# A change to a kernel

A Trainium2 kernel in Tile for eight cores. Each change is traced through the code before it is run; then its result is given, and at the end why.

## The inputs

From the reference program:

~~~python
D_MODEL = 2048
BATCH = 1
SEQ = 256
DEPTH = 1
GRID_W = 64
CTX_LEN = 256
GLA_HEADS = 8
GLA_DK = 64
GLA_DV = 128
GLA_RANK = 16
GLA_TAU = 16.0
GLA_CHUNK = 64
DIFF_HEADS = 8
DIFF_DQK = 64
DIFF_DV = 128
D_FF = 5632
CONV_W = 3
Q_BLOCK = 128
ROPE_THETA = 10000.0
EPS = 1e-6
GLA_QK = GLA_HEADS * GLA_DK
GLA_V = GLA_HEADS * GLA_DV
DIFF_QK = DIFF_HEADS * 2 * DIFF_DQK
DIFF_V = DIFF_HEADS * DIFF_DV
IN_SIZES = [GLA_QK, GLA_QK, GLA_V, GLA_V, GLA_RANK, GLA_RANK, DIFF_QK, DIFF_QK, DIFF_V]
D_IN = sum(IN_SIZES)
IN_OFFSETS = [int(v) for v in np.cumsum(IN_SIZES)[:-1]]
kernel_name = "hybrid_gla_diffattn_convffn_dit_block"
~~~

The reference program's inputs, by name, type and shape, before any split over the cores:

~~~text
x: bfloat16 [1, 256, 2048]
c: bfloat16 [1, 2048]
ctx: bfloat16 [1, 256, 2048]
c_ctx: bfloat16 [2048]
w_ada: bfloat16 [1, 2048, 12288]
b_ada: bfloat16 [1, 12288]
norm1_w: bfloat16 [1, 2048]
w_in: bfloat16 [1, 2048, 6176]
w_a_up_f: bfloat16 [1, 16, 512]
b_a_f: bfloat16 [1, 512]
w_a_up_b: bfloat16 [1, 16, 512]
b_a_b: bfloat16 [1, 512]
gla_onorm_w: bfloat16 [1, 128]
diff_qnorm_w: bfloat16 [1, 64]
diff_knorm_w: bfloat16 [1, 64]
lambda_q1: bfloat16 [1, 64]
lambda_k1: bfloat16 [1, 64]
lambda_q2: bfloat16 [1, 64]
lambda_k2: bfloat16 [1, 64]
diff_onorm_w: bfloat16 [1, 128]
w_proj_gla: bfloat16 [1, 1024, 2048]
w_proj_diff: bfloat16 [1, 1024, 2048]
w_gate: bfloat16 [1, 2048, 4096]
b_gate: bfloat16 [1, 4096]
w_out: bfloat16 [1, 2048, 2048]
norm2_w: bfloat16 [1, 2048]
w_up: bfloat16 [1, 2048, 11264]
conv_w: bfloat16 [1, 3, 11264]
conv_b: bfloat16 [1, 11264]
w_down: bfloat16 [1, 5632, 2048]
~~~

## The kernel

This version passes the check below.

~~~python
import math
import numpy as np
import concourse.bass as bass
from concourse import mybir
bf = mybir.dt.bfloat16
f32 = mybir.dt.float32
f16 = mybir.dt.float16
AF = mybir.ActivationFunctionType
OP = mybir.AluOpType
AX = mybir.AxisListType
EPS = 1e-6
D = 2048
LN8 = math.log(0.125)
UP, WG, WP, WO, WIA, WIB, XT, LO, HX, HC, ADA, QK = 0, 45056, 61440, 69632, 77824, 94208, 103424, 119808, 136192, 144448, 152704, 169088
U2 = 32768
def input_shard_spec():
    return {}
def _consts():
    import ml_dtypes
    bfl = ml_dtypes.bfloat16
    ident = np.eye(128, dtype=np.float32)
    rot = np.zeros((128, 128), np.float32)
    for m in range(128):
        if m % 32 < 16:
            rot[m + 16, m] = -1.0
        else:
            rot[m - 16, m] = 1.0
    inv = 10000.0 ** (-np.arange(16, dtype=np.float64) / 16)
    pos = np.arange(256)
    ang = np.zeros((128, 256))
    for p in range(128):
        d = p % 64
        t = (pos // 64) if d < 32 else (pos % 64)
        ang[p] = t * inv[d % 16]
    cf = np.concatenate([rot, np.cos(ang), np.sin(ang)], axis=1).astype(np.float16)
    blk = np.zeros((128, 128), np.float32)
    blk[:64, :64] = 1
    blk[64:, 64:] = 1
    cb = np.concatenate([ident, blk], axis=1).astype(bfl)
    return cf, cb
def kernel(tc, ins, outs):
    nc = tc.nc
    G = [list(range(8))]
    pid = nc.partition_id()
    V, S, P, T = nc.vector, nc.scalar, nc.gpsimd, nc.tensor
    cf_np, cb_np = _consts()
    cf_d = nc.inline_tensor(cf_np, name="cst_f16")
    cb_d = nc.inline_tensor(cb_np, name="cst_bf16")
    from contextlib import ExitStack
    es = ExitStack()
    big = es.enter_context(tc.sbuf_pool(name="big", bufs=1))
    psp = es.enter_context(tc.psum_pool(name="ps", bufs=1))
    sm = es.enter_context(tc.sbuf_pool(name="sm", bufs=1))
    def B(name, shape, dt, off):
        return big.tile(shape, dt, name=name, offset=off)
    def t(name, shape, dt):
        return sm.tile(shape, dt, name=name)
    NB = {"p": 2, "a": 2, "g": 2, "t": 1, "f": 1}
    def ps(name, shape, dt=f32, tag="a"):
        return psp.tile(shape, dt, name=name, tag=tag, bufs=NB[tag])
    def act(out, in_, func, **kw):
        S.activation(out, in_, func, **kw)
    def inv1p(out, in_):
        act(out, in_, AF.Ln, bias=1.0)
        act(out, out, AF.Exp, scale=-1.0)
    def rms_(out, in_, n):
        act(out, in_, AF.Ln, scale=1.0 / n, bias=epsT[0:in_.shape[0], :])
        return S.activation(out, out, AF.Exp, scale=-0.5)
    S.preload_act_table_set("natural_log_exp_and_others")
    dq_ = nc.sync
    wdep = mybir.DependencyInfo(mybir.DependencyClass.Sync, mybir.DependencyReason.DATA)
    ndep = mybir.DependencyInfo(mybir.DependencyClass.NoSync, mybir.DependencyReason.DATA)
    chain = []
    def order_after(inst, prev):
        tc.add_manual_dep(inst.ins, prev.ins.name, ndep, reason="issue order on one engine")
    def wload(out, in_, win=3, after=None):
        i_ = dq_.dma_start(out=out, in_=in_).ins
        if after is not None:
            tc.add_manual_dep(i_, after.name, wdep, reason="keep the queues free for an exchange")
        elif len(chain) >= win:
            tc.add_manual_dep(i_, chain[-win].name, wdep, reason="bound the number of weight loads in flight")
        chain.append(i_)
    xs = B("xs", [64, D], bf, HX)
    dq_.dma_start(out=xs[0:32, :], in_=ins["ctx"][0, bass.ds(pid * 32, 32), :])
    dq_.dma_start(out=xs[32:64, :], in_=ins["x"][0, bass.ds(pid * 32, 32), :])
    identb_t = t("identb", [128, 256], bf)
    S.dma_start(out=identb_t[:], in_=cb_d[:, 0:256])
    identb, blkb = identb_t[:, 0:128], identb_t[:, 128:256]
    svc = t("svc", [32, 128], bf)
    S.dma_start(out=svc[0:16, :], in_=ins["c"][0, :].rearrange("(r q) -> r q", q=128))
    S.dma_start(out=svc[16:32, :], in_=ins["c_ctx"][:].rearrange("(r q) -> r q", q=128))
    sv0 = t("sv0", [16, 128], bf)
    S.dma_start(out=sv0[0:12, :], in_=ins["b_ada"][0].rearrange("(j m) -> j m", j=6)[:, bass.ds(pid * 256, 256)].rearrange("j (r q) -> j r q", q=128))
    S.dma_start(out=sv0[12:14, :], in_=ins["norm1_w"][0, bass.ds(pid * 256, 256)].rearrange("(r q) -> r q", q=128))
    for rr, nm in ((14, "diff_knorm_w"), (15, "diff_qnorm_w")):
        P.dma_start(out=sv0[rr:rr + 1, :].rearrange("p (a b) -> p a b", a=2), in_=ins[nm][0:1, :].unsqueeze(1).to_broadcast([1, 2, 64]))
    epsT = t("epsT", [128, 1], f32)
    P.memset(epsT[:], EPS)
    onesb_t = t("onesb", [128, 128], bf)
    P.memset(onesb_t[:], 1.0)
    onesf_t = t("onesf", [128, 128], f32)
    P.memset(onesf_t[:], 1.0)
    onesb, onesf = onesb_t[:], onesf_t[:]
    wadav = ins["w_ada"][0].rearrange("(k p) n -> p k n", p=128)
    ada0 = B("ada0", [128, 16, 2, 256], bf, ADA)
    for kq in range(2):
        for j in range(2):
            wload(ada0[:, kq * 8:kq * 8 + 8, j, :], wadav[:, kq * 8:kq * 8 + 8, bass.ds(j * 2048 + pid * 256, 256)], win=4)
    winv = ins["w_in"][0].rearrange("(k p) n -> p k n", p=128)
    wiB = B("wiB", [128, 16, 288], bf, WIB)
    wiA = B("wiA", [128, 16, 512], bf, WIA)
    cb = t("cb", [128, 1024], bf)
    cf = t("cf", [128, 128 + 512], f16)
    def load_wa(j, base):
        for hk in range(2):
            wload(wiA[:, hk * 8:hk * 8 + 8, j * 128:j * 128 + 128], winv[:, hk * 8:hk * 8 + 8, bass.ds(base + pid * 128, 128)])
    wload(wiA[:, 0:8, 128:256], winv[:, 0:8, bass.ds(3104 + 1024 + pid * 128, 128)], win=8)
    sv = t("sv", [128, 128], bf)
    V.memset(sv[:], 0.0)
    sv2 = t("sv2", [128, 128], bf)
    V.memset(sv2[:], 0.0)
    R_BADA, R_N1, R_N2, R_BG, R_BA, R_GON, R_DON, R_QN, R_KN = 0, 12, 14, 16, 20, 21, 22, 15, 14
    R_CB, R_CW, R_CBT, R_CWT = 0, 10, 40, 41
    cps = ps("cps", [128, 32], bf, tag="t")
    T.transpose(cps[:, 0:32], svc[:], identb[0:32, 0:32])
    cT = t("cT", [128, 32], f32)
    ce = t("ce", [128, 32], f32)
    V.tensor_copy(out=cT[:], in_=cps[:])
    cea = S.activation(ce[:], cT[:], AF.Exp, scale=-1.0)
    V.tensor_scalar(ce[:], ce[:], 1.0, None, OP.add)
    V.reciprocal(ce[:], ce[:])
    V.tensor_mul(cT[:, 0:32], cT[:, 0:32], ce[:])
    c4 = t("c4", [128, 16, 4], bf)
    for i in range(2):
        V.tensor_copy(out=c4[:, :, 2 * i], in_=cT[:, 16 * i:16 * i + 16])
        c4i = V.tensor_sub(c4[:, :, 2 * i + 1], cT[:, 16 * i:16 * i + 16], c4[:, :, 2 * i])
    sqj = B("sqj", [64, D], bf, HX + 4096)
    ssx = t("ssx", [64, 1], f32)
    act(sqj[:], xs[:], AF.Square, accum_out=ssx[:])
    rst = t("rst", [64, 1], f32)
    order_after(cea, rms_(rst[:], ssx[:], D))
    dgr = t("dgr", [64, 64], f16)
    V.tensor_scalar(dgr[:], identb[0:64, 0:64], rst[:], None, OP.mult)
    xTm = B("xTm", [128, 2, 16, 32], f16, HC + 1024)
    xtp = [ps("xtp", [128, 8, 64]) for i in range(2)]
    for k in range(16):
        xtl = T.matmul(xtp[k // 8][:, k % 8, :], lhsT=xs[:, k * 128:k * 128 + 128], rhs=dgr[:], start=True, stop=True)
    for i in range(2):
        x_ = (V.tensor_copy if i == 0 else S.copy)(out=xTm[:, 1, i * 8:i * 8 + 8, :], in_=xtp[i][:, :, 32:64])
        if i == 0:
            xtc = x_
    xT = [B(f"xT{i}", [128, 8, 16, 32], f16, XT + 8192 * i) for i in range(2)]
    AB = t("AB", [128, 8, 2, 2, 2], f32)
    cps0 = ps("cps0", [128, 16], bf, tag="f")
    order_after(T.transpose(cps0[:], sv0[:], identb[0:16, 0:16]), xtl)
    svt0_ = t("svt0", [128, 16], f32)
    svt0 = svt0_[:]
    order_after(V.tensor_copy(out=svt0, in_=cps0[:]), xtc)
    nb0 = t("nb0", [128, 2], f32)
    V.tensor_scalar(nb0[:], svt0[:, 2:4], 1.0, None, OP.add)
    ev, mms = [], []
    def ada_mm(w, cols, n, name, tag="t"):
        p_ = ps(name, [128, 2, n], tag=tag)
        for h in range(2):
            for k in range(16):
                mms.append(T.matmul(p_[:, h, :], lhsT=w[:, k, h * 128:h * 128 + 128], rhs=c4[:, k, cols], start=(k == 0), stop=(k == 15)))
        return ada_ev(p_, n, name)
    def ada_ev(p_, n, name):
        s_ = t(name + "s", [128, 2, n], f32)
        if n == 2:
            i_ = V.tensor_copy(out=s_[:], in_=p_[:])
            order_after(i_, mgi)
        else:
            for h in range(2):
                i_ = V.tensor_copy(out=s_[:, h, :], in_=p_[h][:])
        ev.append(i_.ins)
        return s_
    a0p = [[ps(f"a0_{j}", [128, 4], tag="p"), ps(f"a0_{j}", [128, 4], tag="tf"[j])] for j in range(2)]
    for kq in range(2):
        for j in range(2):
            for h in range(2):
                for k in range(kq * 8, kq * 8 + 8):
                    mms.append(T.matmul(a0p[j][h][:], lhsT=ada0[:, k, j, h * 128:h * 128 + 128], rhs=c4[:, k, :], start=(k == 0), stop=(k == 15)))
    ABm = t("ABm", [128, 2, 2, 2], f32)
    for j in range(2):
        s_ = ada_ev(a0p[j], 4, f"a0_{j}")
        s4 = s_[:].rearrange("p h (c l) -> p c h l", l=2)
        o_ = ABm[:, 1 - j, :, :]
        V.tensor_add(o_, s4[:, :, :, 0], s4[:, :, :, 1])
        V.tensor_add(o_, o_, (nb0[:] if j == 1 else svt0[:, 0:2]).unsqueeze(1).to_broadcast([128, 2, 2]))
    abm = V.tensor_mul(ABm[:, 0, :, :], ABm[:, 0, :, :], svt0[:, 12:14].unsqueeze(1).to_broadcast([128, 2, 2]))
    wload(wiA[:, 8:16, 128:256], winv[:, 8:16, bass.ds(3104 + 1024 + pid * 128, 128)], after=abm.ins)
    wload(wiB[:, :, 64:128], winv[:, :, bass.ds(512 + pid * 64, 64)], after=abm.ins)
    wload(wiB[:, :, 128:160], winv[:, :, 3072:3104], after=abm.ins)
    cs = ExitStack()
    c = cs.enter_context(tc.collective(replica_groups=G, shared_outs=[xT[0][:], xT[1][:], AB[:]], sems=3))
    sx, sab, sc_ = c.sems
    ix = c.remote_dma_broadcast_einops(xT[1][:].rearrange("p r k t -> p r (k t)"), xTm[:, 1, :, :].rearrange("p k t -> p (k t)"), remote_sem=sx, repeat="R p f -> S p R f")
    iab = c.remote_dma_broadcast_einops(AB[:].rearrange("p r a c h -> p r (a c h)"), ABm[:].rearrange("p a c h -> p (a c h)"), remote_sem=sab, repeat="R p f -> S p R f")
    c.wait_inc(sx, ix, acquire=[xT[1][:]])
    c.wait_inc(sab, iab, acquire=[AB[:]])
    msk = cb[:]
    q = dq_
    q.dma_start(out=sv[R_N2:R_N2 + 2, :], in_=ins["norm2_w"][0, bass.ds(pid * 256, 256)].rearrange("(r q) -> r q", q=128))
    q.dma_start(out=sv[R_BG:R_BG + 4, :], in_=ins["b_gate"][0].rearrange("(j m) -> j m", j=2)[:, bass.ds(pid * 256, 256)].rearrange("j (r q) -> j r q", q=128))
    for i, nm in enumerate(("b_a_f", "b_a_b")):
        q.dma_start(out=sv[R_BA:R_BA + 1, 64 * i:64 * i + 64], in_=ins[nm][0:1, bass.ds(pid * 64, 64)])
    for rr, nm in ((R_GON, "gla_onorm_w"), (R_DON, "diff_onorm_w")):
        q.dma_start(out=sv[rr:rr + 1, :], in_=ins[nm][0:1, :])
    Wa = t("Wa", [128, 128], bf)
    V.memset(Wa[:], 0.0)
    q.dma_start(out=Wa[64:80, 0:64], in_=ins["w_a_up_f"][0, :, bass.ds(pid * 64, 64)])
    q.dma_start(out=Wa[80:96, 64:128], in_=ins["w_a_up_b"][0, :, bass.ds(pid * 64, 64)])
    load_wa(0, 3104)
    tc.add_manual_dep(dq_.dma_start(out=cf[:], in_=cf_d[:, :]).ins, abm.ins.name, wdep, reason="keep the queues free for an exchange")
    wload(wiB[:, :, 0:64], winv[:, :, bass.ds(pid * 64, 64)])
    load_wa(3, 1024)
    load_wa(2, 3104 + 2048)
    rotf, cosT, sinT = cf[:, 0:128], cf[:, 128:384], cf[:, 384:640]
    lamb = t("lamb", [128, 4, 64], bf)
    for i, nm in enumerate(("lambda_q1", "lambda_q2", "lambda_k1", "lambda_k2")):
        q.dma_start(out=lamb[:, i, :], in_=ins[nm][0, :].partition_broadcast(128))
    wload(wiB[:, :, 160:288], winv[:, :, bass.ds(2048 + pid * 128, 128)])
    adaj = {}
    def load_ada(j, off, after=None):
        adaj[j] = B(f"ada{j}", [128, 16, 256], bf, off)
        for hk in range(2):
            wload(adaj[j][:, hk * 8:hk * 8 + 8, :], wadav[:, hk * 8:hk * 8 + 8, bass.ds(j * 2048 + pid * 256, 256)], after=after)
    load_ada(2, ADA)
    load_ada(4, ADA + 8192)
    wg = B("wg", [128, 16, 512], bf, WG)
    wgv = ins["w_gate"][0].rearrange("(k p) n -> p k n", p=128)
    for g in range(2):
        for hk in range(2):
            wload(wg[:, hk * 8:hk * 8 + 8, g * 256:g * 256 + 256], wgv[:, hk * 8:hk * 8 + 8, bass.ds(g * 2048 + pid * 256, 256)])
    xo = t("xo", [128, 2, 256], bf)
    dq_.dma_start(out=xo[:], in_=ins["x"][0].rearrange("(a p) n -> p a n", p=128)[:, :, bass.ds(pid * 256, 256)])
    wp = B("wp", [128, 2, 8, 256], bf, WP)
    for i, nm in enumerate(("w_proj_gla", "w_proj_diff")):
        wload(wp[:, i, :, :], ins[nm][0].rearrange("(k p) n -> p k n", p=128)[:, :, bass.ds(pid * 256, 256)])
    wo = B("wo", [128, 16, 256], bf, WO)
    wov = ins["w_out"][0].rearrange("(k p) n -> p k n", p=128)
    for hk in range(2):
        wload(wo[:, hk * 8:hk * 8 + 8, :], wov[:, hk * 8:hk * 8 + 8, bass.ds(pid * 256, 256)])
    upv = ins["w_up"][0].rearrange("(k p) n -> p k n", p=128)
    up = {}
    def load_up(part, g, hk, after=None, k0=0, k1=8):
        for d_, src, w_ in ((((0, 416, 288),), ((704, 5632 + 352, 352),)), (((288, 0, 416),), ((1056, 5632, 352),)))[part][g]:
            if hk not in up:
                up[hk] = B(f"up{hk}", [128, 8, 1408], bf, UP + 22528 * hk)
            wload(up[hk][:, k0:k1, d_:d_ + w_], upv[:, hk * 8 + k0:hk * 8 + k1, bass.ds(src + pid * 704, w_)], after=after)
    load_up(0, 0, 0)
    qt = B("qt", [128, 8, 256], bf, QK)
    kt = B("kt", [128, 8, 256], bf, QK + 4096)
    P.memset(qt[:], 0.0)
    P.memset(kt[:], 0.0)
    def warm(n, prev, rhs, tag="f"):
        w_ = ps("warm", [128, 512], tag=tag)
        for _ in range(n):
            i_ = T.matmul(w_[:], lhsT=identb, rhs=rhs, start=True, stop=True)
            order_after(i_, prev)
            prev = i_
        return prev
    qt0 = qt[:, 0:2, :].rearrange("p a b -> p (a b)")
    warm(8, mms[-1], qt0)
    hx = B("hx", [128, 16, 256], f16, HX)
    hc = B("hc", [128, 16, 256], f16, HC)
    last_hi = None
    for ci, h_ in ((0, hx), (1, hc)):
        for k in range(16):
            a_ = AB[:, k // 2, 0, ci, k % 2:k % 2 + 1]
            b_ = AB[:, k // 2, 1, ci, k % 2:k % 2 + 1]
            o_ = h_[:, k, :].rearrange("p (r t) -> p r t", t=32)
            i_ = xT[1 - ci][:, :, k, :]
            if k % 3 != 2:
                last_hi = V.tensor_scalar(o_, i_, a_, b_, OP.mult, OP.add)
            else:
                la_ = S.activation(o_, i_, AF.Identity, scale=a_, bias=b_)
                if ci == 0 and k == 2:
                    for i in range(2):
                        order_after(S.copy(out=xTm[:, 0, i * 8:i * 8 + 8, :], in_=xtp[i][:, :, 0:32]), la_)
        if ci == 0:
            first_hi = last_hi
            ic = c.remote_dma_broadcast_einops(xT[0][:].rearrange("p r k t -> p r (k t)"), xTm[:, 0, :, :].rearrange("p k t -> p (k t)"), remote_sem=sc_, repeat="R p f -> S p R f")
            c.wait_inc(sc_, ic, acquire=[xT[0][:]])
    cs.close()
    def group(name, w, c0, m, ci, tag="p"):
        p_ = ps(name, [128, 256], tag=tag)
        h_ = (hx, hc)[ci]
        for k in range(16):
            i_ = T.matmul(p_[0:m, :], lhsT=w[:, k, c0:c0 + m], rhs=h_[:, k, :], start=(k == 0), stop=(k == 15))
            if k == 0 and 0 < len(gmm) < 6:
                order_after(i_, gmm[-1])
        gmm.append(i_)
        return p_
    gmm = []
    kr = B("kr", [128, 512], f16, LO)
    qr = B("qr", [128, 256], f16, LO + 1024)
    def qk_norm(n, p_, wcol, out):
        sq = B(f"sq{n}", [128, 256], bf, LO + 1536 + 512 * n)
        act(sq[:], p_[:], AF.Square)
        sp = ps("nsp", [128, 256], tag="f")
        T.matmul(sp[:], lhsT=blkb, rhs=sq[:], start=True, stop=True)
        rq = B(f"rq{n}", [128, 256], f32, LO + 3072 + 1024 * n)
        rms_(rq[:], sp[:], 64)
        V.scalar_tensor_tensor(out=out, in0=p_[:], scalar=svt0[:, wcol:wcol + 1], in1=rq[:], op0=OP.mult, op1=OP.mult)
    ropes = []
    def rope(n, src, out):
        rp_ = ps("rotp", [128, 256], tag="f")
        order_after(T.matmul(rp_[:], lhsT=rotf, rhs=src, start=True, stop=True), gmm[-1])
        t1 = B(f"t1{n}", [128, 256], f32, LO + 6144 + 1024 * n)
        t2 = B(f"t2{n}", [128, 256], f32, LO + 8192 + 1024 * n)
        (P if n == 0 else V).tensor_tensor(out=t1[:], in0=src, in1=cosT, op=OP.mult)
        V.tensor_tensor(out=t2[:], in0=rp_[:], in1=sinT, op=OP.mult)
        ropes.append(V.tensor_add(out, t1[:], t2[:]))
    p_dk = group("dk", wiA, 128, 128, 0, "a")
    msk3 = cb[:].rearrange("p (n f) -> p n f", n=8)
    P.memset(msk3[:, 0:7, :], 1.0)
    for n in range(1, 7):
        z = 128 >> n
        b3 = msk3[:, n, :].rearrange("p (b f) -> p b f", f=z)
        P.affine_select(out=b3, in_=b3, compare_op=OP.is_ge, fill=0.0, base=0, pattern=[[-z, 128 // z], [0, z]], channel_multiplier=1)
        P.affine_select(out=b3, in_=b3, compare_op=OP.is_ge, fill=0.0, base=z - 1, pattern=[[z, 128 // z], [0, z]], channel_multiplier=-1)
    P.tensor_scalar(msk3[:, 7, :], identb, 0.25, None, OP.mult)
    svp = ps("svp", [128, 128], bf, tag="t")
    order_after(T.transpose(svp[:], sv[:], identb), gmm[-1])
    svt = t("svt", [128, 128], f32)
    order_after(V.tensor_copy(out=svt[:], in_=svp[:]), first_hi)
    dw = t("dw", [128, 1], f32)
    V.tensor_scalar(dw[:], svt[:, R_DON:R_DON + 1], 0.8, None, OP.mult)
    kn = B("kn", [128, 256], f16, LO + 10240)
    qn = B("qn", [128, 256], f16, LO + 10752)
    qk_norm(0, p_dk, R_KN, kn[:])
    warm(4, gmm[-1], qt0, "g")
    p_k = group("gk", wiB, 64, 96, 0)
    gaT = B("gaT", [128, 2, 256], bf, U2 + 11264)
    S.copy(out=gaT[64:96, 1, :], in_=p_k[64:96, :])
    K2 = B("K2", [128, 256], bf, U2 + 10752)
    V.tensor_copy(out=K2[0:64, :], in_=p_k[0:64, :])
    S.copy(out=K2[64:128, ::-1], in_=p_k[0:64, :])
    warm(4, gmm[-1], qt0, "g")
    p_dkc = group("dkc", wiA, 128, 128, 1, "a")
    qk_norm(2, p_dkc, R_KN, kr[:, 0:256])
    rope(0, kn[:], kr[:, 256:512])
    p_kc = group("gkc", wiB, 64, 96, 1)
    S.copy(out=gaT[64:96, 0, :], in_=p_kc[64:96, :])
    K2c = t("K2c", [128, 256], bf)
    V.tensor_copy(out=K2c[0:64, :], in_=p_kc[0:64, :])
    S.copy(out=K2c[64:128, :], in_=p_kc[0:64, :])
    zp = ps("zp", [128, 2, 256], tag="g")
    for g in (1, 0):
        T.matmul(zp[0:64, g, :], lhsT=Wa[64:96, 0:64], rhs=gaT[64:96, g, :], start=True, stop=True)
        T.matmul(zp[64:128, g, :], lhsT=Wa[64:96, 64:128], rhs=gaT[64:96, g, ::-1], start=True, stop=True)
    p_dq = group("dq", wiA, 0, 128, 0, "a")
    qk_norm(1, p_dq, R_QN, qn[:])
    rope(1, qn[:], qr[:])
    p_q = group("gq", wiB, 0, 64, 0)
    Q2 = B("Q2", [128, 256], bf, U2 + 10240)
    V.tensor_copy(out=Q2[0:64, :], in_=p_q[0:64, :])
    S.copy(out=Q2[64:128, ::-1], in_=p_q[0:64, :])
    lp = t("lp", [128, 2, 64], f32)
    order_after(V.tensor_mul(lp[:], lamb[:, 0:2, :], lamb[:, 2:4, :]), ropes[-1])
    le = t("le", [128, 2], f32)
    V.tensor_reduce(out=le[:], in_=lp[:], axis=AX.X, op=OP.add)
    act(le[:], le[:], AF.Exp)
    nlam = t("nlam", [128, 1], f32)
    V.tensor_sub(nlam[:], le[:, 1:2], le[:, 0:1])
    V.tensor_scalar(nlam[:], nlam[:], -0.2, None, OP.add)
    Pm = B("Pm", [128, 2, 2, 512], bf, 144448)
    aT = B("aT", [128, 4, 256], bf, 150592)
    for i in range(2):
        sums = t(f"sums{i}", [128, 2], f32)
        for m in range(2):
            sp = ps("sp", [128, 512])
            T.matmul(sp[:], lhsT=qr[m * 64:m * 64 + 64, i * 128:i * 128 + 128], rhs=kr[m * 64:m * 64 + 64, :], start=True, stop=True)
            mx = t(f"mx{i}{m}", [128, 1], f32)
            V.reduce_max(out=mx[:], in_=sp[:], axis=AX.X)
            V.tensor_scalar(mx[:], mx[:], -0.125, None, OP.mult)
            act(Pm[:, i, m, :], sp[:], AF.Exp, scale=0.125, bias=mx[:], accum_out=sums[:, m:m + 1])
        rc = t(f"rc{i}", [128, 2], f32)
        V.reciprocal(rc[:], sums[:])
        V.tensor_mul(rc[:, 1:2], rc[:, 1:2], nlam[:])
        dgs = []
        for m in range(2):
            d_ = B(f"dgs{i}{m}", [128, 128], bf, HC + 4096 + 256 * (2 * i + m))
            V.tensor_scalar(d_[:], identb, rc[:, m:m + 1], None, OP.mult)
            dgs.append(d_)
        ap_ = ps("ap_", [128, 4, 128])
        for n in range(4):
            for m in range(2):
                T.matmul(ap_[:, n, :], lhsT=Pm[:, i, m, n * 128:n * 128 + 128], rhs=dgs[m][:], start=(m == 0), stop=(m == 1))
        S.copy(out=aT[:, :, i * 128:i * 128 + 128], in_=ap_[:])
    ba = svt[:, R_BA:R_BA + 1]
    az = B("az", [128, 2, 256], f32, 32768)
    mz = B("mz", [128, 2, 256], f32, 34816)
    beta = t("beta", [128, 2, 256], f32)
    act(az[:], zp[:], AF.Abs, bias=ba)
    V.tensor_scalar(mz[:], zp[:], ba, 0.0, OP.add, OP.min)
    act(az[:], az[:], AF.Exp, scale=-1.0)
    act(az[:], az[:], AF.Ln, bias=1.0)
    for g in (0, 1):
        V.tensor_tensor_scan(beta[:, g, :], mz[:, g, :], az[:, g, :], 0.0, OP.add, OP.subtract)
    bc, bx = beta[:, 0, :], beta[:, 1, :]
    bend = t("bend", [128, 1], f32)
    V.tensor_scalar(bend[:], bc[:, 255:256], 1.0 / 16, None, OP.mult)
    Fc = t("Fc", [128, 256], bf)
    act(Fc[0:64, :], bc[0:64, :], AF.Exp, scale=-1.0 / 16, bias=bend[0:64, :])
    act(Fc[64:128, ::-1], bc[64:128, :], AF.Exp, scale=-1.0 / 16, bias=bend[64:128, :])
    kcT = t("kcT", [128, 256], bf)
    V.tensor_mul(kcT[:], K2c[:], Fc[:])
    kcp = ps("kcp", [128, 2, 128], bf, tag="t")
    for i in range(2):
        T.transpose(kcp[:, i, :], kcT[:, i * 128:i * 128 + 128], identb)
    kcs = t("kcs", [128, 2, 128], bf)
    V.tensor_copy(out=kcs[:], in_=kcp[:])
    lnc = t("lnc", [128, 1], f32)
    V.memset(lnc[:], LN8)
    E0 = t("E0", [128, 256], bf)
    act(E0[:], bx, AF.Exp, scale=1.0 / 16, bias=lnc[:])
    qxp = t("qxp", [128, 256], bf)
    V.tensor_mul(qxp[0:64, :], Q2[0:64, :], E0[0:64, :])
    V.tensor_mul(qxp[64:128, ::-1], Q2[64:128, :], E0[64:128, :])
    Dl = B("Dl", [128, 8, 2, 128], f32, 103424)
    Fl = B("Fl", [128, 2, 8, 128], bf, 111616)
    for l in range(8):
        m = 128 >> l
        nb = 256 // (2 * m)
        src = bx.rearrange("p (n h m) -> p n h m", h=2, m=m)
        dst = Dl[:, l, :, :].rearrange("p h (n m) -> p n h m", m=m)
        for h in range(2):
            (V if l < 4 else P).tensor_tensor(out=dst[:, :, h, :], in0=src[:, :, h, :], in1=src[:, :, 1, 0:1].to_broadcast([128, nb, m]), op=OP.subtract)
    act(Fl[:, 0, :, :], Dl[:, :, 0, :], AF.Exp, scale=-1.0 / 16)
    act(Fl[:, 1, :, :], Dl[:, :, 1, :], AF.Exp, scale=1.0 / 16, bias=lnc[:])
    for l in range(8):
        m = 128 >> l
        def vw(a, h):
            return a.rearrange("p (n h m) -> p n h m", h=2, m=m)[:, :, h, :]
        for r0, st_ in ((0, 1), (64, -1)):
            V.tensor_tensor(out=vw(qt[r0:r0 + 64, l, ::st_], 1), in0=vw(Q2[r0:r0 + 64, :], 1),
                            in1=Fl[r0:r0 + 64, 1, l, :].rearrange("p (n m) -> p n m", m=m), op=OP.mult)
            (P if l < 4 else V).tensor_tensor(out=vw(kt[r0:r0 + 64, l, ::st_], 0), in0=vw(K2[r0:r0 + 64, :], 0),
                            in1=Fl[r0:r0 + 64, 0, l, :].rearrange("p (n m) -> p n m", m=m), op=OP.mult)
    yab = t("yab", [128, 2, 256], bf)
    def onorm(op_, name):
        osq = B(name + "sq", [128, 256], bf, U2 + (2048 if name == "d" else 2560))
        act(osq[:], op_[:], AF.Square)
        sp_ = ps(name + "sp", [128, 256], tag="a" if name == "d" else "g")
        T.matmul(sp_[:], lhsT=onesb, rhs=osq[:], start=True, stop=True)
        rr = B(name + "rr", [128, 256], f32, U2 + (0 if name == "d" else 1024))
        rms_(rr[:], sp_[:], 128)
        return rr
    vt = t("vt", [128, 4, 256], bf)
    for n in (0, 1, 2, 3):
        p_ = ps("v", [128, 256], tag="p")
        h_ = (hc, hx)[n // 2]
        for k in range(16):
            T.matmul(p_[:], lhsT=h_[:, k, (n % 2) * 128:(n % 2) * 128 + 128], rhs=wiA[:, k, 256:512], start=(k == 0), stop=(k == 15))
        S.copy(out=vt[:, n, :], in_=p_[:])
    dvt, gvt = vt[:, :, 0:128], vt[:, :, 128:256]
    stp = ps("stp", [128, 128], tag="g")
    for i in range(2):
        T.matmul(stp[:], lhsT=kcs[:, i, :], rhs=gvt[:, i, :], start=(i == 0), stop=(i == 1))
    st = t("st", [128, 128], bf)
    S.copy(out=st[:], in_=stp[:])
    Smm = B("Smm", [128, 2, 8, 128], bf, 115712)
    def rev(ap3, i):
        hi_ = 255 - i * 128
        lo_ = hi_ - 128
        return slice(hi_, lo_ if lo_ >= 0 else None, -1)
    for i in range(2):
        f_ = slice(i * 128, i * 128 + 128)
        b_ = rev(None, i)
        for hh in range(2):
            sc = ps("sc", [128, 4, 128], tag="g")
            for n in range(4):
                l = 1 + hh * 4 + n
                if l < 8:
                    T.matmul(sc[:, n, :], lhsT=kt[:, l, f_], rhs=qt[:, l, f_], start=True, stop=True)
                else:
                    T.matmul(sc[:, n, :], lhsT=K2[0:64, f_], rhs=Q2[0:64, f_], start=True, stop=True)
            V.tensor_tensor(out=Smm[:, i, hh * 4:hh * 4 + 4, :].rearrange("p a b -> p (a b)"), in0=sc[:].rearrange("p a b -> p (a b)"),
                            in1=msk[:, hh * 512:hh * 512 + 512], op=OP.mult)
    xc = ps("xc", [128, 2, 128], tag="g")
    T.matmul(xc[:, 0, :], lhsT=kt[:, 0, 0:128], rhs=qt[:, 0, 128:256], start=True, stop=True)
    T.matmul(xc[:, 1, :], lhsT=kt[:, 0, 128:256], rhs=qt[:, 0, 0:128], start=True, stop=True)
    Xc = t("Xc", [128, 2, 128], bf)
    S.copy(out=Xc[:], in_=xc[:])
    og = ps("og", [128, 256], tag="g")
    for i in range(2):
        f_ = slice(i * 128, i * 128 + 128)
        o_ = og[:, f_]
        T.matmul(o_, lhsT=st[:], rhs=qxp[:, f_], start=True, stop=False)
        T.matmul(o_, lhsT=gvt[:, 3 - i, :], rhs=Xc[:, 1 - i, :], start=False, stop=False)
        for l in range(8):
            T.matmul(o_, lhsT=gvt[:, 2 + i, :], rhs=Smm[:, i, l, :], start=False, stop=(l == 7))
    p_gr = group("gr", wiB, 160, 128, 0)
    egr = B("egr", [128, 256], f32, U2 + 5120)
    act(egr[:], p_gr[:], AF.Exp, scale=-1.0)
    inv1p(egr[:], egr[:])
    Gg = B("Gg", [128, 256], f32, U2 + 6144)
    V.tensor_mul(Gg[:], p_gr[:], egr[:])
    od = ps("od", [128, 256])
    for n in range(4):
        T.matmul(od[:], lhsT=dvt[:, n, :], rhs=aT[:, n, :], start=(n == 0), stop=(n == 3))
    rd = onorm(od, "d")
    yabd = V.scalar_tensor_tensor(out=yab[:, 1, :], in0=od[:], scalar=dw[:], in1=rd[:], op0=OP.mult, op1=OP.mult)
    rg = onorm(og, "g")
    V.tensor_mul(rg[:], rg[:], og[:])
    V.scalar_tensor_tensor(out=yab[:, 0, :], in0=rg[:], scalar=svt[:, R_GON:R_GON + 1], in1=Gg[:], op0=OP.mult, op1=OP.mult)
    gt = B("gt", [128, 4, 256], f32, 119872)
    for j in range(4):
        p_ = group(f"gate{j}", wg, j * 128, 128, 0, tag="p")
        nb_ = t(f"nb{j}", [128, 1], f32)
        V.tensor_scalar(nb_[:], svt[:, R_BG + j:R_BG + j + 1], -1.0, None, OP.mult)
        act(gt[:, j, :], p_[:], AF.Exp, scale=-1.0, bias=nb_[:])
        inv1p(gt[:, j, :], gt[:, j, :])
    load_up(0, 1, 0, after=yabd.ins)
    load_ada(3, HC, after=yabd.ins)
    cbv = ins["conv_b"][0].rearrange("(g m) -> g m", g=2)
    cwv = ins["conv_w"][0].rearrange("j (g m) -> (j g) m", g=2)
    for v_, r_, n in ((cbv, R_CB, 2), (cwv, R_CW, 6)):
        q.dma_start(out=sv2[r_:r_ + 2 * n, :], in_=v_[:, bass.ds(pid * 704 + 416, 256)].rearrange("a (r q) -> r a q", q=128))
        q.dma_start(out=sv2[r_ + 2 * n:r_ + 3 * n, 0:32], in_=v_[:, bass.ds(pid * 704 + 672, 32)])
        q.dma_start(out=sv2[r_ + 2 * n:r_ + 3 * n, 32:128], in_=v_[:, bass.ds(pid * 704, 96)])
        q.dma_start(out=sv2[r_ + 3 * n:r_ + 5 * n, :], in_=v_[:, bass.ds(pid * 704 + 96, 256)].rearrange("a (r q) -> r a q", q=128))
    for g in range(2):
        q.dma_start(out=sv2[R_CBT:R_CBT + 1, 64 * g:64 * g + 64], in_=ins["conv_b"][0:1, bass.ds(g * 5632 + pid * 704 + 352, 64)])
        q.dma_start(out=sv2[R_CWT:R_CWT + 3, 64 * g:64 * g + 64], in_=ins["conv_w"][0, :, bass.ds(g * 5632 + pid * 704 + 352, 64)])
    yall = [B(f"yall{i}", [128, 8, 256], bf, XT + 4096 * i) for i in range(2)]
    mall = [B(f"mall{h}", [128, 8, 256], bf, QK + 4096 * h) for h in range(2)]
    yg = [B(f"yg{h}", [128, 8, 258], bf, XT + 8192 + 4128 * h) for h in range(2)]
    s2all = t("s2all", [128, 8, 2], f32)
    cs = ExitStack()
    c = cs.enter_context(tc.collective(replica_groups=G, shared_outs=[d_[:] for d_ in (*yall, *mall, *yg, s2all)], sems=7))
    incs = [c.remote_dma_broadcast_einops(yall[i][:], yab[:, i, :], remote_sem=c.sems[i], repeat="R p f -> S p R f") for i in range(2)]
    for i in range(2):
        c.wait_inc(c.sems[i], incs[i], acquire=[yall[i][:]])
    mg = [B(f"mg{h}", [128, 256], bf, LO + 12288 + 512 * h) for h in range(2)]
    pj, lpj = {}, None
    for h in range(2):
        for ty in range(2):
            pj[ty, h] = ps("pj", [128, 256], tag="gp"[ty])
            for k in range(8):
                prev = lpj
                lpj = T.matmul(pj[ty, h][:], lhsT=wp[:, ty, k, h * 128:h * 128 + 128], rhs=yall[ty][:, k, :], start=(k == 0), stop=(k == 7))
                if prev is not None:
                    order_after(lpj, prev)
            mt = B(f"mt{ty}{h}", [128, 256], f32, LO + 8192 + 1024 * (ty * 2 + h))
            mti = V.tensor_mul(mt[:], pj[ty, h][:], gt[:, ty * 2 + h, :])
            pj[ty, h] = mt
        mgi = V.tensor_add(mg[h][:], pj[0, h][:], pj[1, h][:])
    ad = {}
    def ada_vec(j, tag="t"):
        s_ = ada_mm(adaj[j], slice(0, 2), 2, f"ad{j}", tag)
        ad[j] = t(f"adv{j}", [128, 2], f32)
        V.tensor_add(ad[j][:], s_[:, :, 0], s_[:, :, 1])
        V.tensor_add(ad[j][:], ad[j][:], svt0[:, 2 * j:2 * j + 2])
    m0 = len(mms)
    ada_vec(2)
    order_after(mms[m0], lpj)
    m0 = len(mms)
    ada_vec(4, "f")
    order_after(mms[m0], lpj)
    load_up(0, 0, 1, after=mti.ins)
    load_up(1, 0, 0, after=mti.ins, k1=4)
    A2 = t("A2", [128, 2], f32)
    V.scalar_tensor_tensor(out=A2[:], in0=ad[4][:], scalar=1.0, in1=svt[:, R_N2:R_N2 + 2], op0=OP.add, op1=OP.mult)
    xop = ps("xop", [128, 2, 256], bf)
    for h in range(2):
        for i in range(2):
            xl = T.transpose(xop[:, h, i * 128:i * 128 + 128], xo[:, i, h * 128:h * 128 + 128], identb)
            order_after(xl, lpj)
    xoT = t("xoT", [128, 2, 256], bf)
    S.copy(out=xoT[:], in_=xop[:])
    idf = t("idf", [128, 128], f32)
    P.tensor_copy(out=idf[:], in_=identb)
    incs = [c.remote_dma_broadcast_einops(mall[h][:], mg[h][:], remote_sem=c.sems[2 + h], repeat="R p f -> S p R f") for h in range(2)]
    for h in range(2):
        c.wait_inc(c.sems[2 + h], incs[h], acquire=[mall[h][:]])
    FT = HX
    xn = t("xn", [128, 2, 256], f32)
    yp = [t(f"yp{h}", [128, 258], bf) for h in range(2)]
    xsq = B("xsq", [128, 2, 256], bf, LO + 13312)
    m0 = len(mms)
    ada_vec(3)
    order_after(mms[m0], xl)
    wop = [ps("wop", [128, 256], tag="p") for h in range(2)]
    lwo = None
    for part, h, r0, r1 in ((0, 0, 0, 8), (0, 1, 0, 4), (1, 0, 0, 8), (0, 1, 4, 8), (1, 1, 0, 8)):
        for r_ in range(r0, r1):
            prev = lwo
            lwo = T.matmul(wop[h][:], lhsT=wo[:, 2 * r_ + part, h * 128:h * 128 + 128], rhs=mall[part][:, r_, :],
                           start=(part == 0 and r_ == 0), stop=(part == 1 and r_ == 7))
            if prev is not None:
                order_after(lwo, prev)
    ypi = []
    for h in range(2):
        V.scalar_tensor_tensor(out=xn[:, h, :], in0=wop[h][:], scalar=ad[2][:, h:h + 1], in1=xoT[:, h, :], op0=OP.mult, op1=OP.add)
        act(xsq[:, h, :], xn[:, h, :], AF.Square)
        V.tensor_copy(out=yp[h][:, 256:257], in_=ad[3][:, h:h + 1])
        V.tensor_sub(yp[h][:, 257:258], ad[3][:, h:h + 1], yp[h][:, 256:257])
        ypi.append(V.tensor_scalar(yp[h][:, 0:256], xn[:, h, :], A2[:, h:h + 1], None, OP.mult).ins)
    svp2 = ps("svp2", [128, 128], bf, tag="t")
    order_after(T.transpose(svp2[:], sv2[:], identb), lwo)
    svt2 = t("svt2", [128, 128], f32)
    V.tensor_copy(out=svt2[:], in_=svp2[:])
    s2p = ps("s2p", [128, 2], tag="t")
    for i in range(2):
        for h in range(2):
            T.matmul(s2p[:, i:i + 1], lhsT=xsq[:, h, i * 128:i * 128 + 128], rhs=onesb[:, 0:1], start=(h == 0), stop=(h == 1))
    s2 = t("s2", [128, 2], f32)
    s2i = V.tensor_copy(out=s2[:], in_=s2p[:])
    xnp = ps("xnp", [128, 2, 256])
    for i in range(2):
        for h in range(2):
            T.transpose(xnp[:, i, h * 128:h * 128 + 128], xn[:, h, i * 128:i * 128 + 128], idf[:])
    xnt = B("xnt", [128, 2, 256], f32, FT + 17088)
    S.copy(out=xnt[:], in_=xnp[:])
    incs = [c.remote_dma_broadcast_einops(d_[:], s_, remote_sem=c.sems[4 + n], repeat="R p f -> S p R f")
            for n, (d_, s_) in enumerate(((yg[0], yp[0][:]), (yg[1], yp[1][:]), (s2all, s2[:])))]
    for n, d_ in enumerate((yg[0], yg[1], s2all)):
        c.wait_inc(c.sems[4 + n], incs[n], acquire=[d_[:]])
    cs.close()
    warm(8, lwo, cb[:, 0:512])
    for part, g, hk in ((0, 1, 1), (1, 0, 0), (1, 0, 1), (1, 1, 0), (1, 1, 1)):
        load_up(part, g, hk, after=s2i.ins, k0=4 if (part, g, hk) == (1, 0, 0) else 0)
    wdv = ins["w_down"][0].rearrange("(r f) n -> f r n", f=704)
    wd = []
    for i in range(6):
        m = 128 if i < 5 else 64
        w_ = B(f"wd{i}", [m, 8, 256], bf, WIA + 4096 * i)
        for p0, p1, c0 in ((0, 32, 672), (32, 128, 0)) if i == 2 else ((0, m, (416, 544, 0, 96, 224, 352)[i]),):
            wload(w_[p0:p1], wdv[c0:c0 + p1 - p0, :, bass.ds(pid * 256, 256)], win=2)
        wd.append(w_)
    acs, ga = [], [B(f"gat{i}", [128 if i < 5 else 64, 8, 256], bf, WG + 4096 * i) for i in range(6)]
    def up_mm(p_, i, g, hk, part):
        for r_ in range(4 * hk, 4 * hk + 4):
            k = 2 * r_ + part
            c_ = g * 768 + i * 128 if i < 5 else 640
            T.matmul(p_[:], lhsT=up[hk][:, k % 8, c_:c_ + 128], rhs=yg[part][:, r_, :],
                     start=(part == 0 and r_ == 0), stop=(part == 1 and r_ == 7))
    upp = {}
    for part in range(2):
        for g in range(2):
            for i in range(2):
                if part == 0:
                    upp[i, g] = ps("upp", [128, 258], tag="pg"[g])
                up_mm(upp[i, g], i, g, 0, part)
    sa = t("sa", [128, 2], f32)
    V.tensor_reduce(out=sa[:], in_=s2all[:].rearrange("p r t -> p t r"), axis=AX.X, op=OP.add)
    act(sa[:], sa[:], AF.Ln, scale=1.0 / D, bias=epsT[:])
    act(sa[:], sa[:], AF.Exp, scale=-0.5)
    def spread(name, col, off, tag):
        hi, lo = t(name + "hi", [128, 2], bf), t(name + "lo", [128, 2], f32)
        V.tensor_copy(out=hi[:], in_=col)
        V.tensor_sub(lo[:], col, hi[:])
        dg_ = B(name + "dg", [128, 2, 2, 128], bf, off)
        for n, v_ in enumerate((hi, lo)):
            for h in range(2):
                V.tensor_scalar(dg_[:, n, h, :], identb, (col if n == 0 else lo[:])[:, h:h + 1], None, OP.mult)
        p_ = ps(name, [128, 256], tag=tag)
        mm_ = [T.matmul(p_[:], lhsT=onesb, rhs=dg_[:, n, :, :].rearrange("p a b -> p (a b)"), start=(n == 0), stop=(n == 1)) for n in range(2)]
        return p_, mm_[0]
    r2p, _ = spread("r2p", sa[:], FT + 20160, "a")
    r2R = B("r2R", [128, 256], f32, FT + 19136)
    r2c = S.copy(out=r2R[:], in_=r2p[:])
    order_after(S.preload_act_table_set("silu_and_others"), r2c)
    def conv(p_, i, g):
        if i < 5:
            cbc = svt2[:, R_CB + 2 * i + g:R_CB + 2 * i + g + 1]
            cw = [svt2[:, R_CW + i * 6 + j * 2 + g:R_CW + i * 6 + j * 2 + g + 1] for j in range(3)]
        else:
            cbc = svt2[:, R_CBT:R_CBT + 1]
            cw = [svt2[:, R_CWT + j:R_CWT + j + 1] for j in range(3)]
        u = big.tile([128, 258], bf, name="u", tag="u", bufs=3, offset=FT)
        sc = big.tile([128, 3], f32, name="scol", tag="scol", bufs=3, offset=FT + 1632)
        V.tensor_reduce(out=sc[:, 0:1], in_=p_[:, 256:258], axis=AX.X, op=OP.add)
        V.tensor_mul(u[:, 1:257], p_[:, 0:256], r2R[:])
        V.tensor_scalar(u[:, 0:258:257], sc[:, 0:1].to_broadcast([128, 2]), -1.0, None, OP.mult)
        P.tensor_add(sc[:, 1:2], cw[0], cw[1])
        P.tensor_add(sc[:, 1:2], sc[:, 1:2], cw[2])
        V.scalar_tensor_tensor(out=sc[:, 2:3], in0=sc[:, 0:1], scalar=sc[:, 1:2], in1=cbc, op0=OP.mult, op1=OP.add)
        a1 = big.tile([128, 256], f32, name="a1", tag="a1", bufs=3, offset=FT + 1728)
        a2 = big.tile([128, 256], f32, name="a2", tag="a2", bufs=4, offset=FT + 4800)
        act(a1[:], u[:, 1:257], AF.Identity, scale=cw[1], bias=sc[:, 2:3])
        V.scalar_tensor_tensor(out=a1[:], in0=u[:, 0:256], scalar=cw[0], in1=a1[:], op0=OP.mult, op1=OP.add)
        V.scalar_tensor_tensor(out=a2[:], in0=u[:, 2:258], scalar=cw[2], in1=a1[:], op0=OP.mult, op1=OP.add)
        return a2
    def up_group(i, g):
        if (i, g) not in upp:
            upp[i, g] = ps("upp", [128, 258], tag="pg"[g])
            for part in range(2):
                up_mm(upp[i, g], i, g, 0, part)
        for part in range(2):
            up_mm(upp[i, g], i, g, 1, part)
        res[i, g] = conv(upp[i, g], i, g)
        if i < 5 and g == 0:
            return
        ac = B(f"ac{i}", [128 if i < 5 else 64, 256], bf, FT + 10944 + 512 * i)
        sg = big.tile([128, 256], f32, name="sg", tag="sg", bufs=2, offset=FT + 8896)
        if i < 5:
            act(sg[:], res[i, 0][:], AF.Silu)
            lac = V.tensor_mul(ac[:], sg[:], res[i, 1][:])
        else:
            act(sg[64:128, :], res[i, 0][0:64, :], AF.Silu)
            lac = V.tensor_mul(ac[:], sg[64:128, :], res[i, 0][64:128, :])
        acs.append(ac)
        return lac
    res = {}
    for i, g in ((0, 0), (0, 1), (1, 0), (1, 1), (2, 0), (3, 0), (4, 0), (2, 1), (3, 1), (4, 1), (5, 0)):
        lac = up_group(i, g)
        if (i, g) == (3, 1):
            load_ada(5, ADA + 8192, after=lac.ins)
    fall = [B(f"fall{i}", [128, 8, 256], bf, XT + 4096 * i) for i in range(2)]
    cs = ExitStack()
    c = cs.enter_context(tc.collective(replica_groups=G, shared_outs=[g_[:] for g_ in (*ga, *fall)], sems=8))
    incs = [c.remote_dma_broadcast_einops(ga[i][:], acs[i][:], remote_sem=c.sems[i], repeat="R p f -> S p R f") for i in range(6)]
    for i in range(6):
        c.wait_inc(c.sems[i], incs[i], acquire=[ga[i][:]])
    fin = [B(f"fin{i}", [128, 256], bf, FT + 16064 + 512 * i) for i in range(2)]
    dmm, dps = [], []
    for tt in range(2):
        dp = ps("dn", [128, 256])
        for i in range(6):
            if tt == 1 and i == 3:
                m0 = len(mms)
                ada_vec(5)
                order_after(mms[m0], dmm[-1])
            if tt == 1 and i == 5:
                g2q, m_ = spread("g2q", ad[5][:], FT + 22208, "f")
                order_after(m_, dmm[-1])
                g2b = B("g2b", [128, 256], f32, FT + 21184)
                S.copy(out=g2b[:], in_=g2q[:])
            for rr in range(8):
                dmm.append(T.matmul(dp[:], lhsT=ga[i][:, rr, tt * 128:tt * 128 + 128], rhs=wd[i][:, rr, :],
                                    start=(i == 0 and rr == 0), stop=(i == 5 and rr == 7)))
        dps.append(dp)
    for tt in range(2):
        f1 = B(f"f1{tt}", [128, 256], f32, FT + 14016 + 1024 * tt)
        V.tensor_mul(f1[:], dps[tt][:], g2b[:])
        V.tensor_add(fin[tt][:], f1[:], xnt[:, tt, :])
    incs = [c.remote_dma_broadcast_einops(fall[i][:], fin[i][:], remote_sem=c.sems[6 + i], repeat="R p f -> S p R f") for i in range(2)]
    for i in range(2):
        c.wait_inc(c.sems[6 + i], incs[i], acquire=[fall[i][:]])
    cs.close()
    ov = outs[0][0].rearrange("(a p) (r n) -> p a r n", p=128, r=8)
    for tt in range(2):
        (nc.sync, nc.scalar)[tt].dma_start(out=ov[:, tt, :, :], in_=fall[tt][:])
    es.close()
~~~

## The check

Each version is built for the chip and then run in the instruction-level simulator with its race detector on. The run must end, and the outputs must be finite and agree with the reference within bounds. A version can fail by a data race, a semaphore race, a deadlock, NaN or inf, wrong values, a read of memory that it has not written, or a refusal by the build. The simulator fills memory that was never written with NaN and refuses most reads of bytes that still belong to an earlier tile. Tile gives a tile its slot at its first write; tiles of one tag take their slots in the order in which the code first writes them, while other ready work may be reordered; a deadlock over slots is found when the kernel is built.

## Change 1, to the kernel above

~~~diff
--- before.py
+++ after.py
@@ -455,7 +455,7 @@
         h_ = (hc, hx)[n // 2]
         for k in range(16):
             T.matmul(p_[:], lhsT=h_[:, k, (n % 2) * 128:(n % 2) * 128 + 128], rhs=wiA[:, k, 256:512], start=(k == 0), stop=(k == 15))
-        S.copy(out=vt[:, n, :], in_=p_[:])
+        (P.tensor_copy if n else S.copy)(out=vt[:, n, :], in_=p_[:])
     dvt, gvt = vt[:, :, 0:128], vt[:, :, 128:256]
     stp = ps("stp", [128, 128], tag="g")
     for i in range(2):
@@ -506,7 +506,7 @@
     yabd = V.scalar_tensor_tensor(out=yab[:, 1, :], in0=od[:], scalar=dw[:], in1=rd[:], op0=OP.mult, op1=OP.mult)
     rg = onorm(og, "g")
     V.tensor_mul(rg[:], rg[:], og[:])
-    V.scalar_tensor_tensor(out=yab[:, 0, :], in0=rg[:], scalar=svt[:, R_GON:R_GON + 1], in1=Gg[:], op0=OP.mult, op1=OP.mult)
+    yabg = V.scalar_tensor_tensor(out=yab[:, 0, :], in0=rg[:], scalar=svt[:, R_GON:R_GON + 1], in1=Gg[:], op0=OP.mult, op1=OP.mult)
     gt = B("gt", [128, 4, 256], f32, 119872)
     for j in range(4):
         p_ = group(f"gate{j}", wg, j * 128, 128, 0, tag="p")
@@ -514,8 +514,8 @@
         V.tensor_scalar(nb_[:], svt[:, R_BG + j:R_BG + j + 1], -1.0, None, OP.mult)
         act(gt[:, j, :], p_[:], AF.Exp, scale=-1.0, bias=nb_[:])
         inv1p(gt[:, j, :], gt[:, j, :])
-    load_up(0, 1, 0, after=yabd.ins)
-    load_ada(3, HC, after=yabd.ins)
+    load_up(0, 1, 0, after=yabg.ins)
+    load_ada(3, HC, after=yabg.ins)
     cbv = ins["conv_b"][0].rearrange("(g m) -> g m", g=2)
     cwv = ins["conv_w"][0].rearrange("j (g m) -> (j g) m", g=2)
     for v_, r_, n in ((cbv, R_CB, 2), (cwv, R_CW, 6)):
~~~

### Trace

1. The diff, hunk by hunk.
 - Hunk 1: in the loop `for n in (0, 1, 2, 3)`, the copy of `p_` (PSUM, tag "p", two slots, [128, 256] f32) into `vt[:, n, :]` (SBUF bf16) stays `S.copy` for n = 0 and becomes `P.tensor_copy` for n = 1, 2, 3.
 - Hunk 2: the instruction that writes `yab[:, 0, :]` gets the name `yabg`; its operands are unchanged.
 - Hunk 3: `load_up(0, 1, 0, ...)` and `load_ada(3, HC, ...)` take `after=yabg.ins` in place of `yabd.ins`.

2. Hunk 1, which engine and memory. `P` comes from `V, S, P, T = nc.vector, nc.scalar, nc.gpsimd, nc.tensor`, so `P.tensor_copy` is a GpSimd instruction named explicitly, not an engine-agnostic one that the scheduler could route elsewhere. The expression `(P.tensor_copy if n else S.copy)` runs as follows: n = 0 is falsy and gives `S.copy`; n = 1 gives `P.tensor_copy`; n = 2 the same; the last trip n = 3 the same. Both calls take `out=` and `in_=`, and `P.tensor_copy(out=idf[:], in_=identb)` elsewhere shows the keyword form is valid.

3. Where does `p_` live? `p_ = ps("v", [128, 256], tag="p")`, and `ps` returns `psp.tile(shape, dt, name=name, tag=tag, bufs=NB[tag])` with `psp = es.enter_context(tc.psum_pool(name="ps", bufs=1))`. The tile is in PSUM: 256 × 4 = 1024 bytes per partition, padded to a bank. It has to be there, because `T.matmul(p_[:], ...)` writes it and the matrix engine has no other output path. So on trips 1 to 3 the GpSimd instruction's input operand is a PSUM address.

4. Is such an operand legal? The Trainium skill's PSUM page states that GpSimd can neither read nor write PSUM, that it has no PSUM port at all, and that an instruction of that engine with a PSUM operand fails the back end's verifier. The question is whether other GpSimd calls in the kernel nevertheless read PSUM. The printed ones: `P.dma_start` into `sv0`; `P.memset` on `epsT`, `onesb_t`, `onesf_t`, `qt`, `kt`, `msk3`; `P.affine_select` on `cb`; `P.tensor_scalar(msk3[:, 7, :], identb, ...)`; in `rope`, `(P if n == 0 else V).tensor_tensor(out=t1[:], in0=src, in1=cosT, ...)`, where `src` is `kn` in SBUF, while the product that reads `rp_` in PSUM stays on `V`; the `Dl` subtractions and `kt` products, all on `big` or `sm` tiles; `P.tensor_copy(out=idf[:], in_=identb)`; `P.tensor_add` on `sc`, an SBUF tile. None has a PSUM operand, so trips 1 to 3 introduce an operand kind that the passing code never gives this engine. The suspicion stands: three instructions are unlawful for the engine, on every schedule.

5. Hunk 2. `V.scalar_tensor_tensor` returns the instruction, as `yabd = V.scalar_tensor_tensor(...)` relies on, and `yabg` is assigned before `load_up` is called. The name exists at its first use.

6. Hunk 3, could the later anchor close a cycle? `load_up(0, 1, 0)` fills columns 704 to 1055 of `up[0]` at offset `UP + 0`, region 0 to 22528; `load_ada(3, HC)` fills 8192 bytes at HC, 144448 to 152640, where `hc`, `Pm`, `aT` and `dgs` lay. `yabg` needs `rg`, `og` and `Gg`; `Gg` needs `p_gr`, made from `wiB` and `hx`. Nothing there needs `up` or `adaj[3]`, which are consumed after the exchange. The waits run from weight loads to `yabg` and never back, so no cycle arises.

7. Could the shift disturb later loads? In `wload`, a load with `after` skips the window dependency but is appended to `chain`. The next ones, `load_up(0, 0, 1, after=mti.ins, ...)` and those after `s2i.ins`, carry their own anchors; the `wd` loads use `win=2` and wait on earlier loads. `mti` itself follows the exchange of `yab[:, 0, :]`, hence follows `yabg`, so the order of anchors is kept. The `sv2` loads, written after them in the code, feed `svp2`, much later. Slot releases for HC still rest on the readers of the old tiles. This closes.

8. Weighing. Hunks 2 and 3 only delay prefetches. Hunk 1 hands GpSimd a PSUM source in three instructions, certain before any schedule or value matters; a builder check on the operand's memory is met first. The forecast is a refusal by the build.

Verdict before the run: the build refuses it (chance of passing: 2 in 100).

### Result

The version was refused by the build.

~~~text
ValueError: I-760 (InstTensorCopy): ins[0], tensor 'v_743', is in PSUM, which the Pool engine (nc.gpsimd) cannot read or write, and the compiler refuses it. Issue this instruction on nc.vector or nc.scalar, or give it a tensor in SBUF
~~~

## Trying a fix

Steps 3 and 4 of the trace found this fault: I-760 is a tensor_copy whose ins[0], 'v_743', is the PSUM tile named "v", handed to the Pool engine on trips 1 to 3. A repair must give these three copies an engine that reads PSUM; VectorE keeps them off ScalarE.

~~~diff
--- before.py
+++ after.py
@@ -456,5 +456,5 @@
         for k in range(16):
             T.matmul(p_[:], lhsT=h_[:, k, (n % 2) * 128:(n % 2) * 128 + 128], rhs=wiA[:, k, 256:512], start=(k == 0), stop=(k == 15))
-        (P.tensor_copy if n else S.copy)(out=vt[:, n, :], in_=p_[:])
+        (V.tensor_copy if n else S.copy)(out=vt[:, n, :], in_=p_[:])
     dvt, gvt = vt[:, :, 0:128], vt[:, :, 128:256]
     stp = ps("stp", [128, 128], tag="g")
~~~

VectorE may read the PSUM tile and write bf16 to SBUF, so the refusal goes, and no other Pool call has a PSUM operand. New risks: the copies join the VectorE queue, where the slots of tag "p" must still be freed, and the loads anchored on yabg start later. The copies need only matmuls over hc, hx and wiA, so no cycle over slots is seen. Values stay within rounding of the passing version. Chance of passing: 88 in 100.

The patched version passed the check.

The patched version passed the check, though it was not run on a chip. The patch cures the fault itself and does not only quiet the check, because VectorE can read PSUM. Three copies stay off ScalarE, but the change's use of GpSimd for them is given up, so they share VectorE's queue with its other work. The pass covers the `yabg` anchors only together with these copies. The printed code shows no other GpSimd instruction with a PSUM operand to mend.

## Why change 1 failed

The rule, given by the message and the Trainium skill's PSUM page, is that GpSimd can neither read nor write PSUM. The choice of `P` is explicit, so nothing routes the copy to another engine. Before the change, `S.copy` on all four trips protected these lines, because ScalarE can read PSUM.

On a chip. The build refuses this version, so no program exists and nothing reaches a chip.

The trace in hindsight. The forecast was right. Steps 2 to 4 decided it, and they hold.

The refusal left steps 5 to 7 untested on the failing version. The patched version keeps the `yabg` anchors, so its pass bears out in the simulator that the later anchor closes no cycle there. Step 7's remark that slot releases for HC rest on the readers of the old tiles relied on Tile's handling, not on a printed line.

To carry over. When an instruction is moved to `nc.gpsimd`, find the pool of each of its operands, inputs and output: a tile from a PSUM pool, as is every tile that a matmul or a TensorE transpose writes, is refused by the build as a GpSimd operand.
